# Two-layer transformer trunk with attention, pooling mixer, squared-ReLU MLPs and norms

A Trainium2 kernel in Tile, and a series of changes to it. Each change is traced through the code, then its result is given.

The residual stream stays in SBUF as `xt`, with 256 tokens in two row blocks of 128 partitions and 1024 columns. Weights arrive as slabs, all but the pool's through three `raw` buffers; ScalarE copies each slab into a high float32r part and VectorE subtracts to get the low part, and a projection is the sum of three products of high and low parts. Layer 0 runs causal attention and an MLP, layer 1 a windowed pooling mixer and an MLP, and `tail0` and `tail1` finish the last down products together with the next norm. PSUM is used as eight banks: four `d` accumulators, two `u` and two `t`. Recorded reads and writes of tiles set the semaphores between engines, and tiles that share a tag take turns in its slots.

## The inputs

The reference program's inputs, by name, type and shape:

~~~text
x: float32 [1, 256, 1024]
positions: int32 [1, 256]
norm_mix: float32 [2, 1024]
norm_mlp: float32 [2, 1024]
attn_w_qkv: float32 [1, 1024, 3072]
attn_w_o: float32 [1, 1024, 1024]
pool_w: float32 [1, 4, 256, 256]
pool_scale: float32 [1, 1024]
conv_w_in: float32 [0, 1024, 3072]
conv_w: float32 [0, 3, 1024]
conv_w_out: float32 [0, 1024, 1024]
mlp_w_up: float32 [2, 1024, 4096]
mlp_w_down: float32 [2, 4096, 1024]
norm_final: float32 [1024]
~~~

## The kernel

This version passes the check below.

~~~python
import math
from contextlib import ExitStack
import numpy as np
import concourse.bass as bass
import concourse.tile as tile
from concourse import mybir
from concourse.masks import make_identity
from concourse._compat import with_exitstack
F32 = mybir.dt.float32
F32R = mybir.dt.float32r
I32 = mybir.dt.int32
AF = mybir.ActivationFunctionType
ALU = mybir.AluOpType
ENG = mybir.EngineType
P = 128
SEQ = 256
D = 1024
DFF = 4096
NH = 8
ROT = 32
KT = D // P
NS = SEQ // P
HALF = 512
QUART = 256
SLAB = 2048
EPS = 1e-6
WINDOWS = (2, 4, 8, 16)
NEG = -1e30
TWO_PI_HI = 6.28125
TWO_PI_MID = 0.0019340515136718750
TWO_PI_LO = 2.0 * math.pi - 6.28125 - 0.0019340515136718750
MAGIC = 12582912.0
PI_LO = 3.1415925
RAW_BUFS = 3
W_BUFS = 5
AHEAD = 3
N_WARM = 4
N_WARM2 = 5
B0 = P + max(WINDOWS)
def _constants():
    t = np.arange(SEQ)
    bands0 = np.zeros((P, 4, B0), np.float32)
    bands1 = np.zeros((P, 4, P), np.float32)
    for g, w in enumerate(WINDOWS):
        m = np.zeros((SEQ, SEQ), np.float64)
        for q in range(SEQ):
            m[max(0, q - w + 1): q + 1, q] = 1.0 / min(q + 1, w)
            m[q, q] -= 1.0
        bands0[:, g] = m[:P, :B0]
        bands1[:, g] = m[P:, P:]
    mask = np.zeros((P, 3, P), np.float32)
    tri = np.where(np.arange(P)[None, :] <= np.arange(P)[:, None], 0.0, NEG)
    mask[:, 0] = tri
    mask[:, 2] = tri
    half = ROT // 2
    freq = (500000.0 ** (-np.arange(0, ROT, 2, dtype=np.float64) / ROT)).astype(np.float32)
    inv = np.zeros((P, 1), np.float32)
    inv[:half, 0] = -freq
    inv[half:ROT, 0] = freq
    return np.concatenate([
        inv, mask.reshape(P, -1), bands0.reshape(P, -1), bands1.reshape(P, -1)
    ], axis=1).astype(np.float32)
C_INV = 0
C_MASK = 1
C_B0 = C_MASK + 3 * P
C_B1 = C_B0 + 4 * B0
C_ALL = C_B1 + 4 * P
@with_exitstack
def tile_trunk(ctx: ExitStack, tc: tile.TileContext, x_in, positions, norm_mix, norm_mlp,
               w_qkv, w_o, pool_w, pool_scale, w_up, w_down, norm_final, consts, out):
    nc = tc.nc
    ctx.enter_context(tc.manual_schedule(engines={ENG.PE, ENG.Activation, ENG.DVE, ENG.Pool, ENG.SP}))
    cpool = ctx.enter_context(tc.tile_pool(name="cpool", bufs=1))
    rawp = ctx.enter_context(tc.tile_pool(name="rawp", bufs=RAW_BUFS))
    wp = ctx.enter_context(tc.tile_pool(name="wp", bufs=W_BUFS))
    work = ctx.enter_context(tc.tile_pool(name="work", bufs=2))
    small = ctx.enter_context(tc.tile_pool(name="small", bufs=2))
    ps_d = ctx.enter_context(tc.tile_pool(name="ps_d", bufs=1, space=bass.MemoryType.PSUM))
    ps_u = ctx.enter_context(tc.tile_pool(name="ps_u", bufs=2, space=bass.MemoryType.PSUM))
    ps_t = ctx.enter_context(tc.tile_pool(name="ps_t", bufs=2, space=bass.MemoryType.PSUM))
    slabs = []
    def rows(ap, r0):
        return ap[r0:r0 + 2 * P, :].rearrange("(k p) f -> p k f", p=P)
    def cols(ap, c0):
        return ap[:, c0:c0 + 2 * P].rearrange("(k p) f -> p k f", p=P)
    wv = w_qkv[:, 2 * D:3 * D]
    for j in range(4):
        slabs.append((("v", j), rows(wv, 2 * P * j)))
    for j in range(4):
        slabs.append((("k", j), cols(w_qkv, D + 2 * P * j)))
        slabs.append((("q", j), cols(w_qkv, 2 * P * j)))
    for j in range(4):
        slabs.append((("o", j), rows(w_o, 2 * P * j)))
    NU = DFF // (2 * P)
    def downs(i):
        if i == NU - 1:
            return [NU - 3]
        if i == NU - 2:
            return [NU - 4]
        return [i - 2, i - 1] if i > 0 and i % 2 == 0 else []
    for l in range(2):
        if l == 1:
            slabs.append((("p", 0), pool_w.rearrange("g (c p) d -> p (g c) d", p=P)))
        for i in range(NU):
            slabs.append((("u%d" % l, i), cols(w_up[l], 2 * P * i)))
            for n in downs(i) + ([NU - 2, NU - 1] if i == NU - 1 else []):
                slabs.append((("d%d" % l, n), rows(w_down[l], 2 * P * n)))
    index = {key: n for n, (key, _) in enumerate(slabs)}
    raws = {}
    halves = {}
    state = {"raw": 0, "next": 0, "cur": 0}
    todo, lows, done, folded = [], [], {}, {}
    def load(i):
        key, ap = slabs[i]
        if key[0] == "p":
            raws[i] = folded["w"]
            return None
        raw = rawp.tile([P, SLAB], F32, tag="raw", name="raw_%s_%d" % key)
        raws[i] = raw
        rv = raw.rearrange("p (k f) -> p k f", k=ap.shape[1])
        if i > 0:
            nc.sync.dma_start(rv, ap)
        return rv
    def load_to(n):
        while state["raw"] <= min(n, len(slabs) - 1):
            load(state["raw"])
            state["raw"] += 1
    def split_steps(i):
        key, ap = slabs[i]
        load_to(i)
        src = raws.pop(i)
        wh = wp.tile([P, SLAB], F32R, tag="wh", name="wh_%s_%d" % key)
        wl = wp.tile([P, SLAB], F32R, tag="wl", name="wl_%s_%d" % key)
        halves[i] = (wh, wl)
        n_piece = 4 if i < 2 else 2
        step = SLAB // n_piece
        def hi(c):
            sl = slice(c * step, (c + 1) * step)
            nc.scalar.activation(wh[:, sl], src[:, sl], AF.Copy)
        def lo(c):
            sl = slice(c * step, (c + 1) * step)
            nc.vector.tensor_tensor(wl[:, sl], src[:, sl], wh[:, sl].bitcast(F32),
                                    op=ALU.subtract)
            if c == n_piece - 1:
                load_to(i + RAW_BUFS)
        return [(lambda c=c: hi(c), lambda c=c: lo(c)) for c in range(n_piece)]
    def hi_step():
        if not todo:
            i = state["next"]
            if i > min(state["cur"] + AHEAD, len(slabs) - 1):
                return False
            todo.extend(split_steps(i))
            state["next"] += 1
        step = todo.pop(0)
        step[0]()
        lows.append((state["next"] - 1, not todo, step[1]))
        return True
    def lo_step():
        if not lows:
            return False
        i, last, f = lows.pop(0)
        f()
        done[i] = done.get(i, 0) + 1
        if last:
            done[i] = 99
        return True
    def pump_h(n):
        for _ in range(n):
            hi_step()
    def pump_l(n):
        for _ in range(n):
            lo_step()
    def pump(n):
        for _ in range(n):
            hi_step()
            while lows:
                lo_step()
    def use(kind, j, pieces=99):
        i = index[(kind, j)]
        state["cur"] = max(state["cur"], i)
        while done.get(i, 0) < pieces:
            if not lo_step():
                hi_step()
        wh, wl = halves[i]
        kk = slabs[i][1].shape[1]
        return (wh.rearrange("p (k f) -> p k f", k=kk), wl.rearrange("p (k f) -> p k f", k=kk))
    warm = cpool.tile([P, P], F32, name="warm")
    nc.vector.memset(warm, 0.0)
    ident = cpool.tile([P, P], F32, name="ident")
    make_identity(nc, ident)
    ones = cpool.tile([P, P], F32, name="ones")
    nc.gpsimd.memset(ones, 1.0)
    xt = cpool.tile([P, NS, D], F32, name="xt")
    x_v = x_in.rearrange("(s p) d -> p s d", p=P)
    grow = cpool.tile([16, P], F32, name="grow")
    grow2 = cpool.tile([16, P], F32, name="grow2")
    def load_x(k, n):
        cs = slice(k * P, (k + n) * P)
        nc.sync.dma_start(xt[:, :, cs], x_v[:, :, cs])
    v0 = load(0)
    state["raw"] = 1
    v0_src = slabs[0][1]
    def load_v0(eng, k, h):
        eng.dma_start(v0[:, k, h * HALF:(h + 1) * HALF], v0_src[:, k, h * HALF:(h + 1) * HALF])
    load_x(0, 1)
    nc.scalar.dma_start(grow, norm_mix.rearrange("l (k p) -> (l k) p", p=P))
    load_v0(nc.sync, 0, 0)
    load_v0(nc.sync, 0, 1)
    load_x(1, 1)
    nc.sync.dma_start(v0[:, 1, :], v0_src[:, 1, :])
    load_x(2, 2)
    raw1 = rawp.tile([P, SLAB], F32, tag="raw", name="raw_v_1")
    raws[1] = raw1
    state["raw"] = 2
    for k in range(2):
        nc.sync.dma_start(raw1[:, k * D:(k + 1) * D], slabs[1][1][:, k, :])
    tiny = cpool.tile([P, 96], F32, name="tiny")[:, 0:1]
    nc.scalar.activation(tiny, warm[:, 0:1], AF.Sqrt)
    load_x(4, 4)
    nc.sync.dma_start(grow2, norm_mlp.rearrange("l (k p) -> (l k) p", p=P))
    inv = cpool.tile([ROT, P], F32, name="inv")[:, 0:1]
    nc.gpsimd.dma_start(inv, consts[0:ROT, C_INV:C_INV + 1])
    pos_i = cpool.tile([ROT, SEQ], I32, name="pos_i")
    nc.gpsimd.dma_start(pos_i, positions.broadcast_to([ROT, SEQ]))
    cst = cpool.tile([P, SLAB], F32, name="cst")[:, 0:C_ALL]
    load_to(RAW_BUFS - 1)
    psb = cpool.tile([P, D], F32, tag="psb", name="psb")
    xs = cpool.tile([P, KT, 2 * SEQ], F32R, name="xs")
    wps = ps_u.tile([P, HALF], F32, tag="u", name="warm_up")
    def keep_warm(n):
        for i in range(n):
            nc.tensor.matmul(wps[:, 0:P], warm, warm, start=True, stop=True)
    keep_warm(N_WARM)
    gcol = cpool.tile([P, P], F32, name="gcol")[:, 0:32]
    def gains(src, c0):
        gps = ps_t.tile([P, HALF], F32, tag="t", name="gps_%d" % c0)
        nc.tensor.transpose(gps[:, 0:16], src, ident[0:16, 0:16])
        nc.vector.tensor_copy(gcol[:, c0:c0 + 16], gps[:, 0:16])
    def transposes(k0, gbase, nm, dtag=None, n=2, t=None, tokens=range(NS)):
        if t is None and dtag:
            t = ps_d.tile([P, HALF], F32, tag=dtag, name="tr_%s_%d" % (nm, k0))
        elif t is None:
            t = ps_t.tile([P, HALF], F32, tag="t", name="tr_%s_%d" % (nm, k0))
        for a in range(n):
            for s in tokens:
                nc.tensor.transpose(t[:, a * SEQ + s * P:a * SEQ + (s + 1) * P],
                                    xt[:, s, (k0 + a) * P:(k0 + a + 1) * P], ident)
        def evac_h():
            for a in range(n):
                k = k0 + a
                nc.scalar.activation(xs[:, k, 0:SEQ], t[:, a * SEQ:(a + 1) * SEQ], AF.Copy,
                                     scale=gcol[:, gbase + k:gbase + k + 1])
        def evac_l():
            for a in range(n):
                k = k0 + a
                nc.vector.scalar_tensor_tensor(xs[:, k, SEQ:2 * SEQ], t[:, a * SEQ:(a + 1) * SEQ],
                                               gcol[:, gbase + k:gbase + k + 1],
                                               xs[:, k, 0:SEQ].bitcast(F32),
                                               op0=ALU.mult, op1=ALU.subtract)
        return evac_h, evac_l
    def both(pair):
        pair[0]()
        pair[1]()
    def mean_square(s, nm):
        return small.tile([P, 2], F32, tag="ssq%d" % s, name="ssq_%s_%d" % (nm, s))
    def square_part(acc, s, h):
        junk = work.tile([P, HALF], F32, tag="junk", name="junk", bufs=1)
        nc.scalar.activation(junk, xt[:, s, h * HALF:(h + 1) * HALF], AF.Square,
                             scale=1.0 / 32.0, accum_out=acc[:, h:h + 1])
    def inv_var(acc, s, nm):
        v = small.tile([P, 1], F32, tag="var%d" % s, name="var_%s_%d" % (nm, s))
        nc.vector.tensor_scalar(v, acc[:, 0:1], acc[:, 1:2], EPS, op0=ALU.add, op1=ALU.add)
        return v
    def rsqrt_steps(acc, s, nm):
        v = small.tile([P, 1], F32, tag="var%d" % s, name="var_%s_%d" % (nm, s))
        sd = small.tile([P, 1], F32, tag="sd%d" % s, name="sd_%s_%d" % (nm, s))
        e = small.tile([P, 1], F32, tag="e%d" % s, name="e_%s_%d" % (nm, s))
        r = small.tile([P, 1], F32, tag="r%d" % s, name="r_%s_%d" % (nm, s))
        def a():
            nc.vector.tensor_scalar(v, acc[:, 0:1], acc[:, 1:2], EPS, op0=ALU.add, op1=ALU.add)
        def b():
            nc.scalar.activation(sd, v, AF.Sqrt)
        def c():
            nc.vector.reciprocal(sd, sd)
            nc.vector.scalar_tensor_tensor(e, v, sd, sd, op0=ALU.mult, op1=ALU.mult)
            nc.vector.tensor_scalar(e, e, -0.5, 1.5, op0=ALU.mult, op1=ALU.add)
            nc.vector.tensor_tensor(r, sd, e, op=ALU.mult)
            return r
        return a, b, c
    def rsqrt(acc, s, nm):
        a, b, c = rsqrt_steps(acc, s, nm)
        a()
        b()
        return c()
    def tok_mm(acc, lh, ll, wh, wl, first, last):
        nc.tensor.matmul(acc, lh, wh, start=first, stop=False)
        nc.tensor.matmul(acc, lh, wl, start=False, stop=False)
        nc.tensor.matmul(acc, ll, wh, start=False, stop=last)
    def chan_hi(acc, w, k, f, first):
        fs = slice(f * P, (f + 1) * P)
        o = acc[:, f * SEQ:(f + 1) * SEQ]
        hi = xs[:, k, 0:SEQ]
        nc.tensor.matmul(o, w[0][:, k, fs], hi, start=first, stop=False, skip_group_check=True)
        nc.tensor.matmul(o, w[1][:, k, fs], hi, start=False, stop=False, skip_group_check=True)
    def chan_lo(acc, w, k, f, last):
        fs = slice(f * P, (f + 1) * P)
        nc.tensor.matmul(acc[:, f * SEQ:(f + 1) * SEQ], w[0][:, k, fs], xs[:, k, SEQ:2 * SEQ],
                         start=False, stop=last, skip_group_check=True)
    def chan_block(acc, w, f):
        for k in range(KT):
            chan_hi(acc, w, k, f, k == 0)
            chan_lo(acc, w, k, f, k == KT - 1)
    def wide_lo(acc, w, k, f, first=True):
        nc.tensor.matmul(acc[:, 0:SEQ], w[1][:, k, f * P:(f + 1) * P], xs[:, k, 0:SEQ],
                         start=first and k == 0, stop=not first and k == KT - 1,
                         skip_group_check=True)
    def wide_hi(acc, w, k, f, first=False):
        nc.tensor.matmul(acc, w[0][:, k, f * P:(f + 1) * P], xs[:, k, :],
                         start=first and k == 0, stop=not first and k == KT - 1,
                         skip_group_check=True)
    def wide_blocks(accs, w, long_first):
        for part in ((wide_hi, wide_lo) if long_first else (wide_lo, wide_hi)):
            for f in range(2):
                for k in range(KT):
                    part(accs[f], w, k, f, part is (wide_hi if long_first else wide_lo))
    def wide_bank(nm, i, f, dtag=None):
        if dtag:
            return ps_d.tile([P, HALF], F32, tag=dtag, name="u_%s_%d_%d" % (nm, i, f))
        if i % 2:
            return ps_t.tile([P, HALF], F32, tag="t", name="u_%s_%d_%d" % (nm, i, f))
        return ps_u.tile([P, HALF], F32, tag="u", name="u_%s_%d_%d" % (nm, i, f))
    def d_banks(nm):
        res = {}
        for s in range(NS):
            for h in range(2):
                res[s, h] = ps_d.tile([P, HALF], F32, tag="d%d%d" % (s, h),
                                      name="d_%s_%d%d" % (nm, s, h))
        return res
    GR = [(0, 0), (1, 0), (0, 1), (1, 1)]
    half = ROT // 2
    rot_a = work.tile([ROT, 2, SEQ], F32, tag="sw", name="rot_a")
    rot_b = work.tile([ROT, 2, SEQ], F32, tag="sw", name="rot_b")
    ang, rot_n = rot_a[:, 0, :], rot_a[:, 1, :]
    rot_h, rot_t = rot_b[:, 0, :], rot_b[:, 1, :]
    sin_t = cpool.tile([ROT, SEQ], F32, name="sin_t")
    cos_t = cpool.tile([P, SEQ], F32, name="cos_t")
    nc.gpsimd.memset(cos_t, 1.0)
    def rotary():
        e = nc.gpsimd
        e.tensor_copy(ang, pos_i)
        e.tensor_scalar(ang, ang, inv, None, op0=ALU.mult)
        e.tensor_scalar(rot_n, ang, 1.0 / (2.0 * math.pi), MAGIC, op0=ALU.mult, op1=ALU.add)
        e.tensor_scalar(rot_n, rot_n, -MAGIC, None, op0=ALU.add)
        e.tensor_scalar(rot_h, rot_n, MAGIC * 4096.0, -MAGIC * 4096.0, op0=ALU.add, op1=ALU.add)
        e.tensor_tensor(rot_n, rot_n, rot_h, op=ALU.subtract)
        for c in (TWO_PI_HI, TWO_PI_MID, TWO_PI_LO):
            for q in (rot_h, rot_n):
                e.tensor_scalar(rot_t, q, c, None, op0=ALU.mult)
                e.tensor_tensor(ang, ang, rot_t, op=ALU.subtract)
    def last_turn():
        nc.vector.tensor_scalar(rot_t, ang, 1.0 / (2.0 * math.pi), MAGIC, op0=ALU.mult, op1=ALU.add)
        nc.vector.tensor_scalar(rot_t, rot_t, -MAGIC, -2.0 * math.pi, op0=ALU.add, op1=ALU.mult)
        nc.vector.tensor_tensor(ang, ang, rot_t, op=ALU.add)
        nc.vector.tensor_scalar(ang, ang, PI_LO, -PI_LO, op0=ALU.min, op1=ALU.max)
    def sines():
        nc.scalar.activation(sin_t, ang, AF.Sin)
        nc.scalar.activation(rot_h, ang, AF.Sin, scale=0.5)
        nc.scalar.activation(tiny, warm[:, 0:1], AF.Exp)
        nc.gpsimd.tensor_tensor(rot_n, rot_h, rot_h, op=ALU.mult)
        nc.gpsimd.tensor_scalar(cos_t[0:ROT, :], rot_n, -2.0, 1.0, op0=ALU.mult, op1=ALU.add)
    rotary()
    dv = d_banks("v")
    acc0 = small.tile([P, 2, NS], F32, tag="acc0", name="acc0", bufs=1)
    h, lo = transposes(0, 0, "a", n=1)
    gains(grow, 0)
    keep_warm(N_WARM2)
    h()
    lo()
    pump_h(1)
    ahead = {0: (1, 1), 1: (2, 2), 3: (4, 2), 5: (6, 2)}
    for k in range(KT):
        wh, wl = use("v", k // 2, 99 if k % 2 else (2 if k < 4 else 1))
        ev = transposes(ahead[k][0], 0, "a", n=ahead[k][1]) if 0 < k and k in ahead else None
        steps = [(n, h) for n in range(3) for h in range(2)]
        if k == 0:
            steps.sort(key=lambda nh: nh[1])
        for n, h in steps:
            if k == 0 and (n, h) == (0, 1):
                both(transposes(1, 0, "a", n=1))
            hs = slice(h * HALF, (h + 1) * HALF)
            for s in range(NS):
                x0 = (SEQ if n == 1 else 0) + s * P
                w = wl if n == 2 else wh
                nc.tensor.matmul(dv[s, h], xs[:, k, x0:x0 + P], w[:, k % 2, hs],
                                 start=k == 0 and n == 0, stop=k == KT - 1 and n == 2)
        if k < 7:
            pump(2 if k < 3 else 1)
        if k == 2:
            load_to(3)
            nc.sync.dma_start(cst, consts)
        if k == 6:
            gains(grow2, 16)
        if ev is not None:
            both(ev)
        if 2 <= k < 6:
            s, h = GR[k - 2]
            junk = work.tile([P, HALF], F32, tag="junk", name="junk", bufs=1)
            nc.scalar.activation(junk, xt[:, s, h * HALF:(h + 1) * HALF], AF.Square,
                                 scale=1.0 / 32.0, accum_out=acc0[:, h, s:s + 1])
        if k == 5:
            var0 = small.tile([P, NS], F32, tag="avar", name="avar", bufs=1)
            r0t = small.tile([P, NS], F32, tag="arst", name="arst", bufs=1)
            e0 = small.tile([P, NS], F32, tag="aerr", name="aerr", bufs=1)
            nc.vector.scalar_tensor_tensor(var0, acc0[:, 0, :], EPS, acc0[:, 1, :],
                                           op0=ALU.add, op1=ALU.add)
            nc.scalar.activation(e0, var0, AF.Sqrt)
            pump_h(1)
            nc.vector.reciprocal(r0t, e0)
            nc.vector.tensor_tensor(e0, var0, r0t, op=ALU.mult)
            nc.vector.tensor_tensor(e0, e0, r0t, op=ALU.mult)
            nc.vector.tensor_scalar(e0, e0, -0.5, 1.5, op0=ALU.mult, op1=ALU.add)
            nc.vector.tensor_tensor(r0t, r0t, e0, op=ALU.mult)
            r0 = [r0t[:, s:s + 1] for s in range(NS)]
            diags = []
            for s in range(NS):
                diag = small.tile([P, P], F32, tag="diag%d" % s, name="diag%d" % s, bufs=1)
                nc.vector.tensor_scalar(diag, ident, r0[s], None, op0=ALU.mult)
                diags.append(diag)
    use("k", 0)
    nc.scalar.activation(tiny, warm[:, 0:1], AF.Sin)
    pump_h(2)
    last_turn()
    sines()
    use("q", 0)
    vsb = cpool.tile([P, NS, D], F32, tag="vsb", name="vsb")
    def v_evac(s, h):
        nc.scalar.activation(vsb[:, s, h * HALF:(h + 1) * HALF], dv[s, h], AF.Copy, scale=r0[s])
    rb = ps_t.tile([P, HALF], F32, tag="t", name="rb")
    for s in range(NS):
        nc.tensor.matmul(rb[:, s * P:(s + 1) * P], ones, diags[s], start=True, stop=True)
    scale = 1.0 / math.sqrt(P)
    tab = {}
    def tables():
        for nm, c in (("k", 1.0), ("q", scale)):
            ct = cpool.tile([P, 1, SEQ], F32, name="ct_" + nm)
            st = cpool.tile([ROT, 1, SEQ], F32, name="st_" + nm)
            nc.vector.scalar_tensor_tensor(ct[:, 0, :], rb[:, 0:SEQ], c, cos_t, op0=ALU.mult, op1=ALU.mult)
            nc.vector.scalar_tensor_tensor(st[:, 0, :], rb[0:ROT, 0:SEQ], c, sin_t, op0=ALU.mult, op1=ALU.mult)
            tab[nm] = (ct, st)
    swap = [(i + half) % ROT for i in range(ROT)]
    def qk_bank(nm, j):
        return ps_u.tile([P, HALF], F32, tag="u", name="u_%s_%d" % (nm, j))
    def qk_evac(nm, j, u):
        ct, st = tab[nm]
        t = work.tile([P, 2, SEQ], F32, tag="X", name="t_%s_%d" % (nm, j), bufs=4)
        sw = work.tile([ROT, 2, SEQ], F32, tag="sw", name="sw_%s_%d" % (nm, j), bufs=2)
        uv = u.rearrange("p (f t) -> p f t", f=2)
        nc.vector.stream_shuffle(sw.rearrange("p f t -> p (f t)"), u[0:ROT, :], swap)
        nc.vector.tensor_tensor(t, uv, ct.broadcast_to([P, 2, SEQ]), op=ALU.mult)
        e = nc.vector if j == 0 else nc.gpsimd
        e.tensor_tensor(sw, sw, st.broadcast_to([ROT, 2, SEQ]), op=ALU.mult)
        e.tensor_tensor(t[0:ROT], t[0:ROT], sw, op=ALU.add)
        return t
    qk = {}
    prob = {}
    mask = cst[:, C_MASK:C_MASK + 3 * P]
    def scores(j):
        q, k = qk["q", j], qk["k", j]
        pr = []
        mx = small.tile([P, 4], F32, tag="mx", name="mx_%d" % j)
        sums = small.tile([P, 4], F32, tag="sums", name="sums_%d" % j)
        for a in range(2):
            sp = ps_t.tile([P, HALF], F32, tag="t", name="s_%d_%d" % (j, a))
            nc.tensor.matmul(sp[:, 0:P], q[:, a, 0:P], k[:, a, 0:P], start=True, stop=True)
            nc.tensor.matmul(sp[:, P:3 * P], q[:, a, P:2 * P], k[:, a, :], start=True, stop=True)
            pa = work.tile([P, 3 * P], F32, tag="Y", name="p_%d_%d" % (j, a), bufs=4)
            for b, (c0, c1) in enumerate(((0, P), (P, 3 * P))):
                nc.vector.tensor_tensor_reduce(
                    pa[:, c0:c1], sp[:, c0:c1], mask[:, c0:c1], scale=-1.0, scalar=-NEG,
                    op0=ALU.add, op1=ALU.min, accum_out=mx[:, 2 * a + b:2 * a + b + 1])
            pr.append(pa)
        pump_h(1)
        for a in range(2):
            for b, (c0, c1) in enumerate(((0, P), (P, 3 * P))):
                i = 2 * a + b
                nc.scalar.activation(pr[a][:, c0:c1], pr[a][:, c0:c1], AF.Exp, scale=-1.0,
                                     bias=mx[:, i:i + 1], accum_out=sums[:, i:i + 1])
        pump_l(1)
        nc.vector.reciprocal(sums, sums)
        for a in range(2):
            for b, (c0, c1) in enumerate(((0, P), (P, 3 * P))):
                i = 2 * a + b
                nc.vector.tensor_scalar(pr[a][:, c0:c1], pr[a][:, c0:c1], sums[:, i:i + 1], None,
                                        op0=ALU.mult)
        prob[j] = pr
    pts = {}
    def prob_t(j):
        res = []
        for a in range(2):
            tp = ps_t.tile([P, HALF], F32, tag="t", name="pt_%d_%d" % (j, a))
            for b in range(3):
                nc.tensor.transpose(tp[:, b * P:(b + 1) * P], prob[j][a][:, b * P:(b + 1) * P], ident)
            pt = work.tile([P, 3 * P], F32, tag="Z", name="pts_%d_%d" % (j, a), bufs=4)
            nc.scalar.activation(pt, tp[:, 0:3 * P], AF.Copy)
            res.append(pt)
        pts[j] = res
    ah = cpool.tile([P, NH, SEQ], F32R, tag="ah", name="ah")
    al = cpool.tile([P, NH, SEQ], F32R, tag="al", name="al")
    def attend(j):
        o = ps_t.tile([P, HALF], F32, tag="t", name="o_%d" % j)
        for a in range(2):
            hs = slice((2 * j + a) * P, (2 * j + a + 1) * P)
            nc.tensor.matmul(o[:, a * SEQ:(a + 1) * SEQ], vsb[:, 0, hs], pts[j][a][:, 0:2 * P],
                             start=True, stop=False)
            nc.tensor.matmul(o[:, a * SEQ + P:(a + 1) * SEQ], vsb[:, 1, hs],
                             pts[j][a][:, 2 * P:3 * P], start=False, stop=True)
        ov = o.rearrange("p (a t) -> p a t", a=2)
        nc.scalar.activation(ah[:, 2 * j:2 * j + 2, :], ov, AF.Copy)
        nc.vector.tensor_tensor(al[:, 2 * j:2 * j + 2, :], ov,
                                ah[:, 2 * j:2 * j + 2, :].bitcast(F32), op=ALU.subtract)
    for j in range(4):
        w = use("k", j)
        u = qk_bank("k", j)
        chan_block(u, w, 0)
        if j == 0:
            tables()
            pump_h(2)
            v_evac(0, 0)
            v_evac(1, 0)
        else:
            pump(1)
        if j >= 2:
            attend(j - 2)
        chan_block(u, w, 1)
        if j == 0:
            v_evac(0, 1)
            v_evac(1, 1)
        qk["k", j] = qk_evac("k", j, u)
        if j >= 1:
            scores(j - 1)
        else:
            pump_l(2)
            pump(2)
        w = use("q", j)
        u = qk_bank("q", j)
        chan_block(u, w, 0)
        pump(1)
        chan_block(u, w, 1)
        qk["q", j] = qk_evac("q", j, u)
        if j >= 1:
            prob_t(j - 1)
        pump(1)
    def wo_group(j, w, s, h):
        hs = slice(h * HALF, (h + 1) * HALF)
        for a in range(2):
            kt = 2 * j + a
            ts = slice(s * P, (s + 1) * P)
            tok_mm(do[s, h], ah[:, kt, ts], al[:, kt, ts], w[0][:, a, hs], w[1][:, a, hs],
                   kt == 0, kt == NH - 1)
    do = d_banks("o")
    w = use("o", 0)
    for s, h in GR[:2]:
        wo_group(0, w, s, h)
    attend(2)
    pump(1)
    for s, h in GR[2:]:
        wo_group(0, w, s, h)
    scores(3)
    w = use("o", 1)
    for s, h in GR:
        wo_group(1, w, s, h)
    pump(3)
    prob_t(3)
    w = use("o", 2)
    for s, h in GR[:2]:
        wo_group(2, w, s, h)
    pump(2)
    attend(3)
    nc.scalar.activation(tiny, warm[:, 0:1], AF.Sqrt)
    for s, h in GR[2:]:
        wo_group(2, w, s, h)
    pump(2)
    def residual(s, h, bank, sc=None):
        xv = xt[:, s, h * HALF:(h + 1) * HALF]
        if sc is None:
            nc.vector.tensor_tensor(xv, bank, xv, op=ALU.add)
        else:
            nc.vector.scalar_tensor_tensor(xv, bank, sc, xv, op0=ALU.mult, op1=ALU.add)
    def up_sum(t, u, f):
        ts = slice(f * SEQ, (f + 1) * SEQ)
        nc.scalar.activation(t[:, ts], u[:, SEQ:2 * SEQ], AF.Copy)
        nc.vector.tensor_tensor(t[:, ts], u[:, 0:SEQ], t[:, ts], op=ALU.add)
    def up_tile(l, i):
        return work.tile([P, HALF], F32, tag="Z", name="t_%d_%d" % (l, i), bufs=4)
    def up_evac(l, i, t):
        hf = work.tile([P, HALF], F32, tag="Z", name="hf_%d_%d" % (l, i), bufs=4)
        hh = work.tile([P, HALF], F32R, tag="X", name="hh_%d_%d" % (l, i), bufs=4)
        hl = work.tile([P, HALF], F32R, tag="Y", name="hl_%d_%d" % (l, i), bufs=4)
        nc.vector.scalar_tensor_tensor(hf, t, 0.0, t, op0=ALU.max, op1=ALU.mult)
        nc.scalar.activation(hh, hf, AF.Copy)
        nc.vector.tensor_tensor(hl, hf, hh.bitcast(F32), op=ALU.subtract)
        return hh, hl
    def first_up(l, gbase, nm):
        w = use("u%d" % l, 0)
        us = [wide_bank(nm, 0, f) for f in range(2)]
        pairs = [(f, k) for f in range(2) for k in range(2)]
        for k0 in range(0, KT + 2, 2):
            for f, k in pairs:
                if k0 < KT:
                    wide_lo(us[f], w, k0 + k, f)
            for f, k in pairs:
                if k0 > 0:
                    wide_hi(us[f], w, k0 - 2 + k, f)
            if k0 < 4:
                both(transposes(k0 + 4, gbase, nm, dtag=("d00", ("d10", "d01")[l])[k0 // 2]))
        t = up_tile(l, 0)
        for f in range(2):
            up_sum(t, us[f], f)
        return up_evac(l, 0, t)
    def mlp(l, hs0, rinv, tail, more):
        hid = {0: hs0}
        dd = None
        for i in range(1, NU):
            w = use("u%d" % l, i)
            t = up_tile(l, i)
            dt = (("d01", "d11"), ("d10", "d11"))[l] if i == 1 else (None, None)
            us = [wide_bank("m%d" % l, i, f, dt[f]) for f in range(2)]
            wide_blocks(us, w, i % 2 == 1 and i < NU - 1)
            pump(1)
            for f in range(2):
                up_sum(t, us[f], f)
            hid[i] = up_evac(l, i, t)
            pump(2)
            more(i)
            for n in downs(i):
                if n == 0:
                    dd = d_banks("m%d" % l)
                w = use("d%d" % l, n)
                for s, h in GR[:2]:
                    down(l, dd, hid, n, w, s, h)
                pump(1)
                for s, h in GR[2:]:
                    down(l, dd, hid, n, w, s, h)
                pump(1)
                hid.pop(n)
        w2 = [(n, use("d%d" % l, n)) for n in (NU - 2, NU - 1)]
        pump(5)
        def last_groups(s, h, mid=None):
            for n, w in w2:
                for a in range(2):
                    down(l, dd, hid, n, w, s, h, (a,))
                    if mid is not None and n == NU - 1 and a == 0:
                        mid()
            residual(s, h, dd[s, h], rinv[0][s])
        def half_group(s, h, q):
            t = ps_t.tile([P, HALF], F32, tag="t", name="dq_%d" % q)
            for n, w in w2:
                hh, hl = hid[n]
                c0 = h * HALF + q * QUART
                for a in range(2):
                    ts = slice(a * SEQ + s * P, a * SEQ + (s + 1) * P)
                    cs = slice(c0, c0 + QUART)
                    tok_mm(t[:, 0:QUART], hh[:, ts], hl[:, ts], w[0][:, a, cs], w[1][:, a, cs],
                           n == NU - 2 and a == 0, n == NU - 1 and a == 1)
            xv = xt[:, s, c0:c0 + QUART]
            nc.vector.scalar_tensor_tensor(xv, t[:, 0:QUART], rinv[0][s], xv, op0=ALU.mult, op1=ALU.add)
        def early(s, h):
            residual(s, h, dd[s, h], rinv[0][s])
        tail(last_groups, early, half_group)
    def down(l, dd, hid, n, w, s, h, rows=(0, 1)):
        hh, hl = hid[n]
        cs = slice(h * HALF, (h + 1) * HALF)
        for a in rows:
            ts = slice(a * SEQ + s * P, a * SEQ + (s + 1) * P)
            tok_mm(dd[s, h], hh[:, ts], hl[:, ts], w[0][:, a, cs], w[1][:, a, cs],
                   n == 0 and a == 0, n == (NU - 3 if l == 1 and s == 1 and h == 1 else NU - 1) and a == 1)
    def rinv_of(acc, nm):
        res = []
        for s in range(NS):
            v = inv_var(acc[s], s, nm)
            ri = small.tile([P, 1], F32, tag="ri%d" % s, name="ri_%s_%d" % (nm, s))
            nc.vector.reciprocal(ri, v)
            res.append(ri)
        return res
    w3 = use("o", 3)
    acc1 = {s: mean_square(s, "b") for s in range(NS)}
    for n, (s, h) in enumerate(GR):
        wo_group(3, w3, s, h)
        residual(s, h, do[s, h])
        if n == 2:
            both(transposes(0, 16, "b"))
    both(transposes(2, 16, "b"))
    hs0 = first_up(0, 16, "m0")
    pump(2)
    rinv0 = []
    pw = cpool.tile([P, SLAB], F32, tag="vsb", name="pw")
    folded["w"] = pw
    def load_pool():
        nc.sync.dma_start(psb, pool_scale.broadcast_to([P, D]))
        nc.sync.dma_start(pw.rearrange("p (k f) -> p k f", k=KT), slabs[index["p", 0]][1])
    def fold(kt):
        g = kt // 2
        cs = slice(kt * 256, (kt + 1) * 256)
        nc.vector.scalar_tensor_tensor(pw[:, cs], pw[:, cs], gcol[:, 8 + kt:9 + kt],
                                       psb[:, g * 256:(g + 1) * 256], op0=ALU.mult, op1=ALU.mult)
    def more0(i):
        if i == 5:
            load_pool()
        if 8 <= i < 12:
            fold(2 * i - 16)
            fold(2 * i - 15)
        if i != 2:
            return
        for s, h in GR:
            square_part(acc1[s], s, h)
        rinv0.append(rinv_of(acc1, "b"))
    acc2 = {s: mean_square(s, "c") for s in range(NS)}
    mr = {}
    def pool_band(s, r, c=1.0):
        c0, c1 = ((C_B0, C_B1), (C_B1, C_ALL))[s]
        m = cst[:, c0:c1]
        nc.vector.tensor_scalar(m, m, r, c, op0=ALU.mult, op1=ALU.mult)
        mr[s] = m.rearrange("p (g t) -> p g t", g=4)
    def pool_bank(g):
        if g < 2:
            return ps_t.tile([P, HALF], F32, tag="t", name="pb_%d" % g)
        return ps_u.tile([P, HALF], F32, tag="u", name="pb_%d" % g)
    def pool_mm(t, g, s):
        for i in range(2):
            c = 2 * g + i
            t0 = i * SEQ + s * P
            nc.tensor.matmul(t[:, t0:t0 + (P, B0)[1 - s]], xt[:, s, c * P:(c + 1) * P],
                             mr[s][:, g, :], start=s == 0 and i == 0, stop=s == 1,
                             skip_group_check=True)
    def pool_evac(t, g, s):
        ts = slice(s * P, (s + 1) * P + (1 - s))
        ov = t.rearrange("p (a t) -> p a t", a=2)[:, :, ts]
        dst = (slice(None), slice(2 * g, 2 * g + 2), ts)
        def h():
            nc.scalar.activation(ph[dst], ov, AF.Copy)
        def lo():
            nc.vector.tensor_tensor(pl[dst], ov, ph[dst].bitcast(F32), op=ALU.subtract)
        return h, lo
    ph = cpool.tile([P, KT, SEQ], F32R, tag="ah", name="ph")
    pl = cpool.tile([P, KT, SEQ], F32R, tag="al", name="pl")
    pb = []
    def tail0(groups, early, half_group):
        for h in range(2):
            groups(0, h)
            square_part(acc2[0], 0, h)
        a, b, c = rsqrt_steps(acc2[0], 0, "c")
        pump_h(1)
        a()
        b()
        pump_l(1)
        pool_band(0, c())
        groups(1, 0)
        square_part(acc2[1], 1, 0)
        acc = acc2[1]
        part = small.tile([P, 1], F32, tag="part", name="part_c", bufs=1)
        nc.vector.tensor_scalar(part, acc[:, 0:1], EPS, None, op0=ALU.add)
        los = []
        def first_tile(g):
            pb.append(pool_bank(g))
            pool_mm(pb[g], g, 0)
            h, lo = pool_evac(pb[g], g, 0)
            h()
            los.append(lo)
        def mid():
            first_tile(0)
            first_tile(1)
        groups(1, 1, mid)
        los.pop(0)()
        los.pop(0)()
        first_tile(2)
        square_part(acc, 1, 1)
        v = small.tile([P, 1], F32, tag="var1", name="v_c")
        y = small.tile([P, 1], F32, tag="sd1", name="y_c")
        e = small.tile([P, 1], F32, tag="e1", name="e_c")
        r = small.tile([P, 1], F32, tag="r1", name="r_c")
        nc.scalar.activation(y, acc[:, 1:2], AF.Sqrt, bias=part)
        first_tile(3)
        los.pop(0)()
        nc.vector.tensor_tensor(v, acc[:, 1:2], part, op=ALU.add)
        nc.vector.reciprocal(y, y)
        nc.vector.scalar_tensor_tensor(e, v, y, y, op0=ALU.mult, op1=ALU.mult)
        nc.vector.scalar_tensor_tensor(r, e, -3.0, y, op0=ALU.add, op1=ALU.mult)
        los.pop(0)()
        pool_band(1, r, -0.5)
    mlp(0, hs0, rinv0, tail0, more0)
    wp_h, wp_l = use("p", 0)
    dp = d_banks("p")
    acc3 = {s: mean_square(s, "d") for s in range(NS)}
    def pool_lin(s, g):
        bank = dp[s, g // 2]
        o = bank[:, (g % 2) * 256:(g % 2 + 1) * 256]
        ts = slice(s * P, (s + 1) * P)
        cc = (2 * g, 2 * g + 1)
        for c in cc:
            for w in (wp_h, wp_l):
                nc.tensor.matmul(o, ph[:, c, ts], w[:, c, :], start=c == cc[0] and w is wp_h,
                                 stop=False)
        for c in cc:
            nc.tensor.matmul(o, pl[:, c, ts], wp_h[:, c, :], start=False, stop=c == cc[1])
    for g in range(4):
        pool_lin(0, g)
    residual(0, 0, dp[0, 0])
    for g in range(4):
        pool_mm(pb[g], g, 1)
        both(pool_evac(pb[g], g, 1))
    pool_lin(1, 0)
    pool_lin(1, 1)
    tr = [ps_t.tile([P, HALF], F32, tag="t", name="tr_d_%d" % (2 * i)) for i in range(2)]
    for i in range(2):
        transposes(2 * i, 24, "d", t=tr[i], tokens=(0,))
    residual(1, 0, dp[1, 0])
    residual(0, 1, dp[0, 1])
    pool_lin(1, 2)
    h, lo = transposes(0, 24, "d", t=tr[0], tokens=(1,))
    h()
    pool_lin(1, 3)
    residual(1, 1, dp[1, 1])
    lo()
    both(transposes(2, 24, "d", t=tr[1], tokens=(1,)))
    gfb = cpool.tile([P, D], F32, tag="psb", name="gfb")
    hs1 = first_up(1, 24, "m1")
    pump(2)
    rinv1 = []
    def more1(i):
        if i != 2:
            return
        for s, h in GR:
            square_part(acc3[s], s, h)
        rinv1.append(rinv_of(acc3, "d"))
        nc.sync.dma_start(gfb, norm_final.broadcast_to([P, D]))
    acc4 = {s: mean_square(s, "e") for s in range(NS)}
    o_v = out.rearrange("(s p) d -> p s d", p=P)
    def gained(yg, s, c0, c1, c=1.0):
        nc.vector.scalar_tensor_tensor(yg[:, c0:c1], xt[:, s, c0:c1], c, gfb[:, c0:c1],
                                       op0=ALU.mult, op1=ALU.mult)
    def send(yg, s, r):
        cut = 384
        nc.scalar.activation(yg[:, 0:cut], yg[:, 0:cut], AF.Copy, scale=r)
        nc.vector.tensor_scalar(yg[:, cut:D], yg[:, cut:D], r, None, op0=ALU.mult)
        nc.scalar.dma_start(o_v[:, s, 0:cut], yg[:, 0:cut])
        nc.sync.dma_start(o_v[:, s, cut:D], yg[:, cut:D])
    def tail1(groups, early, half_group):
        yg = cpool.tile([P, D], F32, tag="ah", name="yg_0")
        for h in range(2):
            groups(0, h)
            square_part(acc4[0], 0, h)
            gained(yg, 0, h * HALF, (h + 1) * HALF)
        early(1, 1)
        send(yg, 0, rsqrt(acc4[0], 0, "e"))
        yg = cpool.tile([P, D], F32, tag="al", name="yg_1")
        groups(1, 0)
        square_part(acc4[1], 1, 0)
        gained(yg, 1, 0, HALF, -0.5)
        acc = small.tile([P, 2], F32, tag="var0", name="acc_q")
        part = small.tile([P, 1], F32, tag="sd0", name="part")
        v = small.tile([P, 1], F32, tag="var1", name="v_last")
        y = small.tile([P, 1], F32, tag="sd1", name="y_last")
        e = small.tile([P, 1], F32, tag="e1", name="e_last")
        r = small.tile([P, 1], F32, tag="r1", name="r_last")
        for q in range(2):
            half_group(1, 1, q)
            c0 = HALF + q * QUART
            junk = work.tile([P, HALF], F32, tag="junk", name="junk", bufs=1)
            nc.scalar.activation(junk[:, 0:QUART], xt[:, 1, c0:c0 + QUART], AF.Square,
                                 scale=1.0 / 32.0, accum_out=acc[:, q:q + 1])
            gained(yg, 1, c0, c0 + QUART, -0.5)
            if q == 0:
                nc.vector.tensor_scalar(part, acc4[1][:, 0:1], acc[:, 0:1], EPS,
                                        op0=ALU.add, op1=ALU.add)
        nc.scalar.activation(y, acc[:, 1:2], AF.Sqrt, bias=part)
        nc.vector.tensor_tensor(v, acc[:, 1:2], part, op=ALU.add)
        nc.vector.reciprocal(y, y)
        nc.vector.scalar_tensor_tensor(e, v, y, y, op0=ALU.mult, op1=ALU.mult)
        nc.vector.scalar_tensor_tensor(r, e, -3.0, y, op0=ALU.add, op1=ALU.mult)
        send(yg, 1, r)
    mlp(1, hs1, rinv1, tail1, more1)
_INS = ["x", "positions", "norm_mix", "norm_mlp", "attn_w_qkv", "attn_w_o", "pool_w",
        "pool_scale", "mlp_w_up", "mlp_w_down", "norm_final"]
def _program(nc, shapes):
    ap = {}
    for name, (shape, dt) in shapes.items():
        ap[name] = nc.dram_tensor("in_%s_dram" % name, shape, dt, kind="ExternalInput").ap()
    out = nc.dram_tensor("out_0_dram", (1, SEQ, D), F32, kind="ExternalOutput").ap()
    with tile.TileContext(nc) as tc:
        tile_trunk(tc, ap["x"][0], ap["positions"], ap["norm_mix"], ap["norm_mlp"],
                   ap["attn_w_qkv"][0], ap["attn_w_o"][0], ap["pool_w"][0], ap["pool_scale"],
                   ap["mlp_w_up"], ap["mlp_w_down"], ap["norm_final"], ap["consts"], out[0])
def kernel(**inputs):
    import concourse.bacc as _bacc
    from concourse.bass_utils import run_bass_kernel_spmd as _run
    nc = _bacc.Bacc("TRN2", target_bir_lowering=False, num_devices=1)
    arrays, shapes = {}, {}
    for name in _INS:
        a = np.ascontiguousarray(inputs[name])
        if name == "norm_final":
            a = a.reshape(1, D)
        arrays["in_%s_dram" % name] = a
        shapes[name] = (a.shape, mybir.dt.from_np(a.dtype))
    c = _constants()
    arrays["in_consts_dram"] = c
    shapes["consts"] = (c.shape, F32)
    _program(nc, shapes)
    r = _run(nc, [arrays], core_ids=[0])
    return r.results[0]["out_0_dram"]
~~~

## The check

Each version is built for the chip and then run in the instruction-level simulator with its race detector on. The run must end, and the outputs must be finite and agree with the reference within bounds. A version can fail by a data race (a PSUM bank conflict among them), a semaphore race, a deadlock, NaN or inf, wrong values, a read of memory that it has not written, or a refusal by the build. The simulator fills memory that was never written with NaN and refuses most reads of bytes that still belong to an earlier tile. Tile gives a tile its slot at its first write; tiles of one tag take their slots in the order in which the code first writes them, while other ready work may be reordered; a deadlock over slots is found when the kernel is built.

## Change 1, to the kernel above

~~~diff
--- before.py
+++ after.py
@@ -838,12 +838,17 @@
     def gained(yg, s, c0, c1, c=1.0):
         nc.vector.scalar_tensor_tensor(yg[:, c0:c1], xt[:, s, c0:c1], c, gfb[:, c0:c1],
                                        op0=ALU.mult, op1=ALU.mult)
-    def send(yg, s, r):
-        cut = 384
-        nc.scalar.activation(yg[:, 0:cut], yg[:, 0:cut], AF.Copy, scale=r)
-        nc.vector.tensor_scalar(yg[:, cut:D], yg[:, cut:D], r, None, op0=ALU.mult)
-        nc.scalar.dma_start(o_v[:, s, 0:cut], yg[:, 0:cut])
-        nc.sync.dma_start(o_v[:, s, cut:D], yg[:, cut:D])
+    def send(yg, s, r, widths=((384,), (640,))):
+        c0 = 0
+        for eng, ws in zip((nc.scalar, nc.sync), widths):
+            for n in ws:
+                ys = yg[:, c0:c0 + n]
+                if eng is nc.scalar:
+                    nc.scalar.activation(ys, ys, AF.Copy, scale=r)
+                else:
+                    nc.vector.tensor_scalar(ys, ys, r, None, op0=ALU.mult)
+                eng.dma_start(o_v[:, s, c0:c0 + n], ys)
+                c0 += n
     def tail1(groups, early, half_group):
         yg = cpool.tile([P, D], F32, tag="ah", name="yg_0")
         for h in range(2):
@@ -868,16 +873,16 @@
             junk = work.tile([P, HALF], F32, tag="junk", name="junk", bufs=1)
             nc.scalar.activation(junk[:, 0:QUART], xt[:, 1, c0:c0 + QUART], AF.Square,
                                  scale=1.0 / 32.0, accum_out=acc[:, q:q + 1])
-            gained(yg, 1, c0, c0 + QUART, -0.5)
-            if q == 0:
+            if q == 1:
                 nc.vector.tensor_scalar(part, acc4[1][:, 0:1], acc[:, 0:1], EPS,
                                         op0=ALU.add, op1=ALU.add)
+            gained(yg, 1, c0, c0 + QUART, -0.5)
         nc.scalar.activation(y, acc[:, 1:2], AF.Sqrt, bias=part)
         nc.vector.tensor_tensor(v, acc[:, 1:2], part, op=ALU.add)
         nc.vector.reciprocal(y, y)
         nc.vector.scalar_tensor_tensor(e, v, y, y, op0=ALU.mult, op1=ALU.mult)
         nc.vector.scalar_tensor_tensor(r, e, -3.0, y, op0=ALU.add, op1=ALU.mult)
-        send(yg, 1, r)
+        send(yg, 1, r, ((192, 192), (320, 320)))
     mlp(1, hs1, rinv1, tail1, more1)
 _INS = ["x", "positions", "norm_mix", "norm_mlp", "attn_w_qkv", "attn_w_o", "pool_w",
         "pool_scale", "mlp_w_up", "mlp_w_down", "norm_final"]
~~~

The change lets `send` scale and store a row in pieces of given widths, and computes `part` in the second pass of the `q` loop, ahead of `gained`. Two things are to be checked: whether the pieces in `widths` cover the 1024 columns of `yg` once each, and whether `part` is written from complete sums before the `AF.Sqrt` activation reads it as bias.

`send` starts at `c0 = 0`, adds `n` after each piece, and does not reset `c0` between `nc.scalar` and `nc.sync`. For block 0 the default widths give columns 0–383 and 384–1023. For block 1 the widths passed give 0–191, 192–383, 384–703 and 704–1023. Both lists add up to 1024, and `ys` is the same view in the scaling instruction and in `dma_start`, so each column is scaled and stored once.

`part` reads `acc4[1][:, 0:1]` and `acc[:, 0:1]`. The first is written by `square_part(acc4[1], 1, 0)` ahead of the loop, the second by the activation of q = 0. At q = 1 both are present; that pass's activation writes column 1, which `part` does not read. The `AF.Sqrt` activation takes column 1 as input and `part` as bias, so 512 + 256 + 256 columns enter the sum. It stands after the loop and depends on the write of `part`.

Verdict: it passes the check.

Result: the version passed the check.

## Change 2, to the kernel above

~~~diff
--- before.py
+++ after.py
@@ -695,6 +695,7 @@
     rinv0 = []
     pw = cpool.tile([P, SLAB], F32, tag="vsb", name="pw")
     folded["w"] = pw
+    psb = cpool.tile([P, D], F32, tag="psb", name="psb")
     def load_pool():
         nc.sync.dma_start(psb, pool_scale.broadcast_to([P, D]))
         nc.sync.dma_start(pw.rearrange("p (k f) -> p k f", k=KT), slabs[index["p", 0]][1])
@@ -850,10 +851,12 @@
             groups(0, h)
             square_part(acc4[0], 0, h)
             gained(yg, 0, h * HALF, (h + 1) * HALF)
-        early(1, 1)
-        send(yg, 0, rsqrt(acc4[0], 0, "e"))
+            if h == 0:
+                early(1, 1)
+        r = rsqrt(acc4[0], 0, "e")
+        groups(1, 0)
+        send(yg, 0, r)
         yg = cpool.tile([P, D], F32, tag="al", name="yg_1")
-        groups(1, 0)
         square_part(acc4[1], 1, 0)
         gained(yg, 1, 0, HALF, -0.5)
         acc = small.tile([P, 2], F32, tag="var0", name="acc_q")
@@ -868,10 +871,10 @@
             junk = work.tile([P, HALF], F32, tag="junk", name="junk", bufs=1)
             nc.scalar.activation(junk[:, 0:QUART], xt[:, 1, c0:c0 + QUART], AF.Square,
                                  scale=1.0 / 32.0, accum_out=acc[:, q:q + 1])
-            gained(yg, 1, c0, c0 + QUART, -0.5)
-            if q == 0:
+            if q == 1:
                 nc.vector.tensor_scalar(part, acc4[1][:, 0:1], acc[:, 0:1], EPS,
                                         op0=ALU.add, op1=ALU.add)
+            gained(yg, 1, c0, c0 + QUART, -0.5)
         nc.scalar.activation(y, acc[:, 1:2], AF.Sqrt, bias=part)
         nc.vector.tensor_tensor(v, acc[:, 1:2], part, op=ALU.add)
         nc.vector.reciprocal(y, y)
~~~

The change makes a second `psb` tile just before `load_pool`, moves `early(1, 1)` and `groups(1, 0)` earlier in `tail1`, and computes `part` at `q == 1`. Two things are to be checked: whether `load_pool` and `fold` use the same `psb` with its one slot free when written, and whether `dd[1, 1]` is complete when `early` reads it.

`load_pool` and `fold` look up `psb` when they are called, at i = 5 and at i = 8 to 11 of layer 0. By then the name stands for the second tile, so the load writes it and the eight `fold` calls read it. The first `psb` is neither written nor read and takes no slot. On tag `psb`, with one slot in `cpool`, the first write is thus the `pool_scale` load, which finds the slot empty. `gfb` is written at i = 2 of layer 1, and that load waits for the reads of `fold`.

In layer 1 the loop of `mlp` issues n = 0 to 13, and `down` ends the sum for s = 1, h = 1 at `NU - 3` = 13. `tail1` takes n = 14 and 15 of that quarter through `half_group` into `ps_t` banks, so `dd[1, 1]` is final when `early` reads it. `part` at q = 1 reads column 0 of `acc4[1]` and of `acc`, both written before that pass.

Verdict: it passes the check.

Result: the version passed the check.

## Change 3, on top of change 1

~~~diff
--- before.py
+++ after.py
@@ -855,10 +855,12 @@
             groups(0, h)
             square_part(acc4[0], 0, h)
             gained(yg, 0, h * HALF, (h + 1) * HALF)
-        early(1, 1)
-        send(yg, 0, rsqrt(acc4[0], 0, "e"))
+            if h == 0:
+                early(1, 1)
+        r = rsqrt(acc4[0], 0, "e")
+        groups(1, 0)
+        send(yg, 0, r)
         yg = cpool.tile([P, D], F32, tag="al", name="yg_1")
-        groups(1, 0)
         square_part(acc4[1], 1, 0)
         gained(yg, 1, 0, HALF, -0.5)
         acc = small.tile([P, 2], F32, tag="var0", name="acc_q")
@@ -882,7 +884,7 @@
         nc.vector.reciprocal(y, y)
         nc.vector.scalar_tensor_tensor(e, v, y, y, op0=ALU.mult, op1=ALU.mult)
         nc.vector.scalar_tensor_tensor(r, e, -3.0, y, op0=ALU.add, op1=ALU.mult)
-        send(yg, 1, r, ((192, 192), (320, 320)))
+        send(yg, 1, r, ((352,), (320, 352)))
     mlp(1, hs1, rinv1, tail1, more1)
 _INS = ["x", "positions", "norm_mix", "norm_mlp", "attn_w_qkv", "attn_w_o", "pool_w",
         "pool_scale", "mlp_w_up", "mlp_w_down", "norm_final"]
~~~

The change calls `early(1, 1)` after the first half of row block 0, issues `groups(1, 0)` before the first `send`, and stores the last block in widths 352, 320 and 352. Two things are to be checked: whether `dd[1, 1]` has received its last accumulating matmul when `early` reads it, and whether the new widths cover all 1024 columns of `yg_1` once each.

With NU = 16, `downs` hands out n = 0 to 13 in the loop of `mlp`, and in layer 1 `down` sets the last flag for s = 1, h = 1 at n = 13, a = 1. In the tail only `half_group(1, 1, q)` handles n = 14 and 15 for that quarter, and its bank is a `ps_t` tile. No matmul goes to `dd[1, 1]` after the loop, so `early` reads a finished sum. It updates `xt[:, 1, 512:1024]`, while `groups(0, 1)` works on `dd[0, 1]` and row block 0.

`groups(1, 0)` writes `xt[:, 1, 0:512]` before `square_part(acc4[1], 1, 0)` and `gained` read it, and `send(yg, 0, r)` reads only `yg_0` and the `r0` tile. In the last `send`, `c0` runs 0, 352, 672, 1024: one scalar piece of 352, then 320 and 352 from sync. Each piece starts where the one before it ends, so 1024 columns are stored once.

Verdict: it passes the check.

Result: the version passed the check.

## Change 4, on top of change 3

~~~diff
--- before.py
+++ after.py
@@ -875,10 +875,10 @@
             junk = work.tile([P, HALF], F32, tag="junk", name="junk", bufs=1)
             nc.scalar.activation(junk[:, 0:QUART], xt[:, 1, c0:c0 + QUART], AF.Square,
                                  scale=1.0 / 32.0, accum_out=acc[:, q:q + 1])
-            if q == 1:
+            gained(yg, 1, c0, c0 + QUART, -0.5)
+            if q == 0:
                 nc.vector.tensor_scalar(part, acc4[1][:, 0:1], acc[:, 0:1], EPS,
                                         op0=ALU.add, op1=ALU.add)
-            gained(yg, 1, c0, c0 + QUART, -0.5)
         nc.scalar.activation(y, acc[:, 1:2], AF.Sqrt, bias=part)
         nc.vector.tensor_tensor(v, acc[:, 1:2], part, op=ALU.add)
         nc.vector.reciprocal(y, y)
~~~

The change moves the computation of `part` from the second pass of the `q` loop to the first, and puts `gained` ahead of it. Two things are to be checked: whether the columns of `acc4[1]` and `acc` that `part` reads are written by the end of the first pass, and whether `part` keeps its `sd0` slot until the `AF.Sqrt` activation and the sum into `v` have read it.

`square_part(acc4[1], 1, 0)` stands ahead of the loop and puts the squares of columns 0–511 into `acc4[1][:, 0:1]`. The activation of q = 0 puts those of columns 512–767 into `acc[:, 0:1]`. `part` names exactly these two columns and follows both writers in the code, with a recorded dependency on each. Columns 768–1023 reach `acc[:, 1:2]` in the second pass, and the `AF.Sqrt` activation and the sum into `v` add that column to `part`, so every column enters once. `gained` ahead of `part` writes only `yg`.

Tag `sd0` has two slots in `small` and three tiles in the whole kernel: `sd_c_0`, `sd_e_0` and `part`. `part` comes third; `sd_c_0` has its last read in `tail0`, so a slot is free for it. No tile of the tag follows it, and `y` has tag `sd1`. The value of `part` stays in its slot through the second pass until both readers have used it.

Verdict: it passes the check.

Result: the version passed the check.

## Change 5, on top of change 3

~~~diff
--- before.py
+++ after.py
@@ -862,7 +862,7 @@
         send(yg, 0, r)
         yg = cpool.tile([P, D], F32, tag="al", name="yg_1")
         square_part(acc4[1], 1, 0)
-        gained(yg, 1, 0, HALF, -0.5)
+        gained(yg, 1, 0, HALF, 2.0)
         acc = small.tile([P, 2], F32, tag="var0", name="acc_q")
         part = small.tile([P, 1], F32, tag="sd0", name="part")
         v = small.tile([P, 1], F32, tag="var1", name="v_last")
@@ -884,7 +884,7 @@
         nc.vector.reciprocal(y, y)
         nc.vector.scalar_tensor_tensor(e, v, y, y, op0=ALU.mult, op1=ALU.mult)
         nc.vector.scalar_tensor_tensor(r, e, -3.0, y, op0=ALU.add, op1=ALU.mult)
-        send(yg, 1, r, ((352,), (320, 352)))
+        send(yg, 1, r, ((192, 192), (320, 320)))
     mlp(1, hs1, rinv1, tail1, more1)
 _INS = ["x", "positions", "norm_mix", "norm_mlp", "attn_w_qkv", "attn_w_o", "pool_w",
         "pool_scale", "mlp_w_up", "mlp_w_down", "norm_final"]
~~~

The change gives the first half of `yg_1` the factor 2.0 in `gained`, and stores that block in widths of 192, 192, 320 and 320. Two things are to be checked: whether the pieces passed to `send` cover the 1024 columns once each, and whether the factor in every column of `yg_1` is the one that the final `r` calls for.

The last `send` receives ((192, 192), (320, 320)). `c0` runs 0, 192, 384, 704, 1024, so the four pieces meet without a gap and every column of `yg_1` is scaled by `r` and stored once.

After `nc.vector.reciprocal(y, y)`, `y` is 1/√v and `e` = v · y · y is 1. The line `nc.vector.scalar_tensor_tensor(r, e, -3.0, y, op0=ALU.add, op1=ALU.mult)` makes `r` = (1 − 3) / √v = −2 / √v. A column is normalised when its factor in `gained` is −0.5. The two calls in the `q` loop pass −0.5 for columns 512–767 and 768–1023, and these come out right.

The call `gained(yg, 1, 0, HALF, 2.0)` fills columns 0–511, and 2.0 × (−2) = −4. Row block 1, tokens 128–255, is thus stored in its first 512 columns at −4 times the normalised value. The error there is five times the right value, over a quarter of the output, so the output does not agree with the reference.

Verdict: it gives wrong values.

Result: the version gave wrong values.

~~~text
output 0 (1, 256, 1024): relative error 2.478e+00 (under 2e-2 is asked for); farthest at (0, 206, 5): 416.9485778808594 for -104.2371826171875
~~~

## Change 6, on top of change 1

~~~diff
--- before.py
+++ after.py
@@ -873,16 +873,16 @@
             junk = work.tile([P, HALF], F32, tag="junk", name="junk", bufs=1)
             nc.scalar.activation(junk[:, 0:QUART], xt[:, 1, c0:c0 + QUART], AF.Square,
                                  scale=1.0 / 32.0, accum_out=acc[:, q:q + 1])
-            if q == 1:
+            gained(yg, 1, c0, c0 + QUART, -0.5)
+            if q == 0:
                 nc.vector.tensor_scalar(part, acc4[1][:, 0:1], acc[:, 0:1], EPS,
                                         op0=ALU.add, op1=ALU.add)
-            gained(yg, 1, c0, c0 + QUART, -0.5)
         nc.scalar.activation(y, acc[:, 1:2], AF.Sqrt, bias=part)
         nc.vector.tensor_tensor(v, acc[:, 1:2], part, op=ALU.add)
         nc.vector.reciprocal(y, y)
         nc.vector.scalar_tensor_tensor(e, v, y, y, op0=ALU.mult, op1=ALU.mult)
         nc.vector.scalar_tensor_tensor(r, e, -3.0, y, op0=ALU.add, op1=ALU.mult)
-        send(yg, 1, r, ((192, 192), (320, 320)))
+        send(yg, 1, r)
     mlp(1, hs1, rinv1, tail1, more1)
 _INS = ["x", "positions", "norm_mix", "norm_mlp", "attn_w_qkv", "attn_w_o", "pool_w",
         "pool_scale", "mlp_w_up", "mlp_w_down", "norm_final"]
~~~

The change computes `part` in the first pass of the `q` loop, after `gained`, and calls the last `send` with its default widths of 384 and 640. Two things are to be checked: whether the default `widths` cover all 1024 columns of `yg_1` once each, and whether `acc[:, 0:1]` and `acc4[1][:, 0:1]` are both written before `part` is formed from them.

The signature of `send` has `widths=((384,), (640,))`. In the last call `c0` is 0 for the scalar piece and 384 for the sync piece, and it ends at 1024. The pieces are columns 0–383 and 384–1023. The three `gained` calls fill 0–511, 512–767 and 768–1023 with the factor −0.5 before that call, so both pieces read written columns, and each column is scaled by `r` and stored once.

`acc4[1][:, 0:1]` is written by `square_part(acc4[1], 1, 0)`, which comes before the `q` loop. `acc[:, 0:1]` is written by the activation at q = 0, through `accum_out=acc[:, q:q + 1]`. `part` follows that activation and the pass's `gained`, and the recorded reads of both columns make VectorE wait for ScalarE's two sums. The activation at q = 1 goes to `acc[:, 1:2]`, so it does not disturb what `part` read. `AF.Sqrt` then adds that last column to the bias `part`, and the variance covers all 1024 columns.

Verdict: it passes the check.

Result: the version passed the check.
